# A change to a kernel

A Trainium2 kernel in Tile. Each change is traced through the code before it is run; then its result is given, and at the end why.

## The inputs

From the reference program:

~~~python
D_MODEL = 1024
BATCH = 1
SEQ = 512
DEPTH = 1
CTX_LEN = 256
GRID_W = 64
N_HEADS = 8
HEAD_DIM = 64
D_ATT = N_HEADS * HEAD_DIM
WIN_ROWS_MAX = 8
WIN_COLS = 16
D_CONV = 512
CONV_WIDTH = 31
N_GROUPS = 4
EXPERTS_PER_GROUP = 8
N_EXPERTS = N_GROUPS * EXPERTS_PER_GROUP
TOP_K_IN_GROUP = 2
D_EXPERT = 512
MOE_BLOCK = 128
NORM_EPS = 1e-6
NEG_INF = -1e30
Q0 = 0
K0 = Q0 + D_ATT
V0 = K0 + D_ATT
GLU0 = V0 + D_ATT
GA0 = GLU0 + 2 * D_CONV
GB0 = GA0 + D_MODEL
D_IN = GB0 + D_MODEL
MIX_WIDTH = D_MODEL
POOL_WIDTH = MIX_WIDTH // 2
POOL_WINDOWS = (2, 4, 8, 16)
N_POOL_GROUPS = len(POOL_WINDOWS)
POOL_GROUP_WIDTH = POOL_WIDTH // N_POOL_GROUPS
ATTN_WIDTH = MIX_WIDTH - POOL_WIDTH
N_HEADS_2 = ATTN_WIDTH // HEAD_DIM
IN_WIDTH = POOL_WIDTH + 3 * ATTN_WIDTH + N_HEADS_2
D_FF = 4 * D_MODEL
BLOCK_Q = 128
LN_EPS = 1e-5
NEG_INF_2 = -1e30
ALPHA = float((2.0 * DEPTH) ** 0.25)
BETA = float((8.0 * DEPTH) ** -0.25)
_drawn_inputs = setup_inputs
def setup_inputs(seed=0):
    out = dict(first_inputs(seed))
    for name, value in second_inputs(seed + 1).items():
        if name != "x":
            out[name + "_2"] = value
    return out
def setup_inputs(seed=0):
    import zlib
    import numpy as np
    out = dict(_drawn_inputs(seed))
    spreads = {}
    factors = {'ctx': 2.951,
     'b_mod': 4.598,
     'norm_mix': 8.0,
     'rpb': 8.0,
     'conv_b': 8.0,
     'conv_ln_g': 8.0,
     'conv_ln_b': 8.0,
     'norm_ffn': 3.773,
     'b_router_group': 8.0,
     'b_router_expert': 8.0,
     'final_norm': 2.734,
     'b_f_2': 64.0,
     'pool_scale_2': 3.064,
     'ln2_b_2': 2.667}
    for name, (base, spread) in spreads.items():
        noise = np.random.default_rng([zlib.crc32(name.encode()), seed]).standard_normal(out[name].shape)
        drawn = base * np.exp(spread * noise) if base else spread * noise
        out[name] = __import__('jax').numpy.asarray(drawn.astype(out[name].dtype))
    for name, factor in factors.items():
        out[name] = (out[name] * factor).astype(out[name].dtype)
    return out
~~~

## The kernel

This version passes the check below. Parts that the changes do not touch are left out, as marked.

~~~python
from contextlib import ExitStack
import numpy as np
import concourse.bass as bass
import concourse.tile as tile
from concourse import mybir
from concourse._compat import with_exitstack
F32 = mybir.dt.float32
F32R = mybir.dt.float32r
BF = mybir.dt.bfloat16
I32 = mybir.dt.int32
AF = mybir.ActivationFunctionType
ALU = mybir.AluOpType
AX = mybir.AxisListType
PSUM = bass.MemoryType.PSUM
P = 128
T = 512
D = 1024
KD = D // P
NT = T // P
CTX = 256
HD = 64
FE = 512
NE = 32
NFIX = 4
N_OF = [64] * 4 + [96] + [64] * 14 + [32] * 13
CAP = 64
PASSES = [(0, 1), (2, 3), (20, 21, 22, 23), (5, 6), (7, 8), (24, 25, 26, 27), (9, 10), (11, 12), (4, 19), (13, 14),
          (15, 16), (17, 18), (28, 29, 30, 31)]
N_POOL = 15
N_FT, N_DK, N_R1, N_R2 = 4, 2, 11, 2
IN_H = [f"{nm}{n}" for nm in ("k_", "q_", "u_") for n in range(4)] + [f"m1{f}" for f in range(2, 32)]
N_HALF, N_LAST = 2, 4
MOD_PE = range(4, 8)
N_EARLY, N_PRE = 7, 16
N_KQ, N_V, N_C, N_A, N_M, N_MR, N_G, N_AO = 4, 1, 9, 7, 13, 2, 4, 1
WROW = 8
GRID = 64
NEG = -1e30
ALPHA = float(2.0 ** 0.25)
TAPS = 31
HALO = 15
NW = 23
NH = 6
V_NORM, V_BSH, V_BSC = 0, 8, 16
V_CONVB, V_LNG, V_LNB, V_POOLS = 24, 28, 32, 36
V_C, V_CC, V_CONVW, V_BF = 40, 48, 56, 180
# ... lines 47 to 51 left out
    def cols(at, nm, w, n0, n=P):
        at.append((nm, (KD, n), [(w, 0, KD, n0, n)]))
    def add(at, nm, w, n0, ns):
        for n in ns:
            cols(at, f"{nm}{n}", w, n0 + P * n)
# ... lines 57 to 72 left out
    for hf in range(2):
# ... lines 74 to 85 left out
    for hf in range(2):
# ... lines 87 to 92 left out
def _window(j):
    return (max(2 * j - 1, 0) * 64, min(2 * j + 3, 8) * 64)
class Stream:
    def __init__(self, units, src, load, split, load_ahead, split_ahead):
        self.load, self.split = load, split
        self.la, self.sa = load_ahead, split_ahead
        self.items, self.raw, self.done, self.low = [], {}, {}, []
        at = 0
        for name, shape, _ in units:
            n = shape[0] * shape[1]
            self.items.append((name, list(shape), src[at:at + P * n].rearrange("(p k n) -> p k n", p=P, k=shape[0])))
            at += P * n
        self.nl = self.ns = self.nu = 0
    def loads(self, upto):
        while self.nl < min(upto, len(self.items)):
            self.raw[self.nl] = self.load(*self.items[self.nl])
            self.nl += 1
    def splits(self, upto):
        while self.ns < min(upto, len(self.items)):
            name, shape, _ = self.items[self.ns]
            self.done[name], low = self.split(name, shape, self.raw.pop(self.ns))
            self.low.extend(low)
            self.ns += 1
    def finish(self):
        while self.low:
            self.low.pop(0)()
    def use(self, name):
        assert self.items[self.nu][0] == name
        self.ahead()
        self.finish()
        self.nu += 1
        return self.done.pop(name)
    def ahead(self):
        self.loads(self.nu + 1 + self.sa)
        self.splits(self.nu + 1 + self.sa)
        self.loads(self.nu + 1 + self.la)
@with_exitstack
def body(ctx, tc, a, out, dbg=None):
    nc = tc.nc
    cpool = ctx.enter_context(tc.tile_pool(name="const", bufs=1))
    wpool = ctx.enter_context(tc.tile_pool(name="w", bufs=NW))
    hpool = ctx.enter_context(tc.tile_pool(name="h", bufs=NH))
    spool = ctx.enter_context(tc.tile_pool(name="small", bufs=4))
    pp = ctx.enter_context(tc.tile_pool(name="ps", bufs=8, space=PSUM))
    dpool = ctx.enter_context(tc.tile_pool(name="dram", bufs=1, space=bass.MemoryType.DRAM))
    def slot(shape, name, dt=F32):
        return wpool.tile([P] + list(shape), dt, name=name, tag="w")
    def hslot(shape, name, dt=F32):
        return hpool.tile([P] + list(shape), dt, name=name, tag="h")
    def const(shape, name, dt=F32):
        return cpool.tile([P] + list(shape), dt, name=name)
    def bank(name, shape=(512,), parts=P):
        return pp.tile([parts] + list(shape), F32, name=name, tag="ps")
    def small(shape, name, dt=F32, bufs=None):
        return spool.tile([P] + list(shape), dt, name=name, tag=name, bufs=bufs)
    def tap(name, ap):
        if dbg is not None and name in dbg:
            nc.gpsimd.dma_start(dbg[name], ap)
    mm = nc.tensor.matmul
    tr = nc.tensor.transpose
    V, S, G = nc.vector, nc.scalar, nc.gpsimd
    ld = nc.sync.dma_start
    def copy(engine, dst, src):
        if engine is S:
            S.activation(dst, src, AF.Copy)
        else:
            V.tensor_copy(dst, src)
    def split(src, hi, lo, engine=None):
        copy(engine or S, hi, src)
        V.tensor_tensor(lo, src, hi, op=ALU.subtract)
    def mm3(o, lh, ll, rh, rl, start, stop):
        mm(o, lh, rh, start=start, stop=False, skip_group_check=True)
        mm(o, lh, rl, start=False, stop=False, skip_group_check=True)
        mm(o, ll, rh, start=False, stop=stop, skip_group_check=True)
    def rsqrt(r, v, shape):
        i = small(shape, f"rs_i{shape[0]}", I32, bufs=2)
        t = small(shape, f"rs_t{shape[0]}", bufs=2)
        V.tensor_scalar(i, v.bitcast(I32), 1, None, op0=ALU.logical_shift_right)
        V.tensor_scalar(r.bitcast(I32), i, -1.0, 1597463007.0, op0=ALU.mult, op1=ALU.add)
        for _ in range(3):
            V.tensor_tensor(t, r, r, op=ALU.mult)
            V.scalar_tensor_tensor(t, t, -0.5, v, op0=ALU.mult, op1=ALU.mult)
            V.scalar_tensor_tensor(r, t, 1.5, r, op0=ALU.add, op1=ALU.mult)
    def rsqrt1(r, v, factor):
        i, t, y = small([1], "rs_i", I32, bufs=4), small([1], "rs_t", bufs=4), small([1], "rs_y", bufs=4)
        V.tensor_scalar(i, v.bitcast(I32), 1, None, op0=ALU.logical_shift_right)
        yield
        V.tensor_scalar(y.bitcast(I32), i, -1.0, 1597463007.0, op0=ALU.mult, op1=ALU.add)
        yield
        for c in (3.0, 12.0, 768.0):
            V.scalar_tensor_tensor(t, y, v, y, op0=ALU.mult, op1=ALU.mult)
            yield
            V.scalar_tensor_tensor(y, t, c, y, op0=ALU.subtract, op1=ALU.mult)
            yield
        V.tensor_scalar(r, y, factor / -8192.0, None, op0=ALU.mult)
    def in_turn(gens, rounds=1000):
        while gens and rounds:
            rounds -= 1
            for g in list(gens):
                if next(g, gens) is gens:
                    gens.remove(g)
    def row_scale(r, ss, eps, n):
        V.tensor_scalar(ss, ss, 1.0 / D, eps, op0=ALU.mult, op1=ALU.add)
        rsqrt(r, ss, [n])
    def load_unit(name, shape, src):
        raw = (hslot if np.prod(shape) <= 1024 else slot)(shape, name + "r")
        ld(raw, src)
        return raw
    def split_unit(name, shape, raw):
        if np.prod(shape) <= 1024 and name in IN_H:
            hi, lo, n = hslot(shape, name + "h", F32R), hslot(shape, name + "l", F32R), shape[0]
        elif np.prod(shape) <= 1024:
            both, n = slot([2] + list(shape), name + "p", F32R), shape[0]
            hi, lo = both[:, 0], both[:, 1]
        else:
            hi, lo, n = slot(shape, name + "h", F32R), slot(shape, name + "l", F32R), shape[0] // 2
        low = []
        for i in range(0, shape[0], n):
            z = slice(i, i + n)
            copy(S, hi[:, z], raw[:, z])
            low.append(lambda z=z: V.tensor_tensor(lo[:, z], raw[:, z], hi[:, z], op=ALU.subtract))
        return (hi, lo), low
    units1, units2 = unit_table()
# ... lines 216 to 222 left out
    def load_x(nm):
        xt = [slot([2, D], f"{nm}{i}") for i in range(2)]
        for i in range(2):
            ld(xt[i], a["x_rows"][i])
        return [xt[t // 2][:, t % 2, :] for t in range(NT)]
    xrow = load_x("x")
    def load_mod(ch, half):
        t = slot([4, 512], f"wmod{ch}_{half}")
        ld(t, a["w_mod"][ch, half])
        return t
# ... lines 233 to 241 left out
    V.memset(sil, 0.0)
    th = small([16], "th", bufs=1)
    S.activation(th, vec[:, V_C:V_C + 16], AF.Tanh, scale=0.5)
    V.tensor_scalar(th, th, 1.0, 0.5, op0=ALU.add, op1=ALU.mult)
    V.tensor_tensor(sil[:, :, 0], th[:, 0:8], vec[:, V_C:V_C + 8], op=ALU.mult)
# ... lines 247 to 256 left out
    def norm_rows(rws, c0):
        n = len(rws)
        for i, r in enumerate(rws):
            if i % 2:
                V.scalar_tensor_tensor(tmp[:, 1], r, 1.0, r, op0=ALU.mult, op1=ALU.mult,
                                       accum_out=ss[:, c0 + i:c0 + i + 1])
            else:
                S.activation(tmp[:, 0], r, AF.Square, accum_out=ss[:, c0 + i:c0 + i + 1])
        row_scale(rstd[:, c0:c0 + n], ss[:, c0:c0 + n], 1e-6, n)
        for i, r in enumerate(rws):
            V.tensor_scalar(r, r, rstd[:, c0 + i:c0 + i + 1], None, op0=ALU.mult)
    def tr_rows(rws, c0, dst):
        for i, xn in enumerate(rws):
            for g in range(2):
                ps = bank(f"xtr{c0 + i}_{g}", (4, P))
                for b in range(4):
                    tr(ps[:, b, :], xn[:, (4 * g + b) * P:(4 * g + b + 1) * P], ident)
                copy((S, V)[g], dst(i, g), ps)
    mcol, A1, pcol = {}, {}, {}
# ... lines 276 to 289 left out
    def mod_done(half):
        mcol[half] = const([2, 4, 2], f"mcol{half}")
        for n in range(2):
            c0 = (V_BSH, V_BSC)[n] + 4 * half
            V.tensor_tensor(mcol[half][:, n], pcol[half][:, n],
                            vec[:, c0:c0 + 4].unsqueeze(2).to_broadcast([P, 4, 2]), op=ALU.add)
        A1[half] = const([4, 2], f"A1{half}")
        c0 = V_NORM + 4 * half
        V.scalar_tensor_tensor(A1[half], mcol[half][:, 1], 1.0,
                               vec[:, c0:c0 + 4].unsqueeze(2).to_broadcast([P, 4, 2]), op0=ALU.add, op1=ALU.mult)
    norm_rows(xrow[0:2], 0)
    norm_rows(xrow[2:4], 2)
    tr_rows(xrow[0:2], 0, lambda i, g: xnT[g][:, :, i * P:(1 + i) * P])
    mod_cols(0)
    tr_rows(xrow[2:4], 2, lambda i, g: xnT[g][:, :, (2 + i) * P:(3 + i) * P])
    mod_cols(2)
    mod_done(0)
    hT_h = [slot([4, T], f"hTh{g}", F32R) for g in range(2)]
    hT_l = [slot([4, T], f"hTl{g}", F32R) for g in range(2)]
    def modulated(half):
        hs = [tmp2[:, k // 2, 512 * (k % 2):512 * (k % 2) + 512] for k in range(4)]
        for k in range(6):
            if k < 4:
                V.tensor_scalar(hs[k], xnT[half][:, k, :], A1[half][:, k, 0:1], mcol[half][:, 0, k, 0:1],
                                op0=ALU.mult, op1=ALU.add)
                copy(S, hT_h[half][:, k, :], hs[k])
            if k > 1:
                V.tensor_tensor(hT_l[half][:, k - 2, :], hs[k - 2], hT_h[half][:, k - 2, :], op=ALU.subtract)
            if k == 2:
                yield
    def HT(k, sl=slice(None)):
        return hT_h[k // 4][:, k % 4, sl], hT_l[k // 4][:, k % 4, sl]
    ws.splits(1)
    m_ = modulated(0)
    next(m_)
    ws.finish()
    for _ in m_:
        pass
    ws.splits(2)
    ws.finish()
    def proj_cols(w, c, ps, ks=range(KD), ctxs=False):
        for k in ks:
            lh, ll = w[0][:, k, c * P:(c + 1) * P], w[1][:, k, c * P:(c + 1) * P]
            rh, rl = (hc[0][:, k, :], hc[1][:, k, :]) if ctxs else HT(k)
            mm3(ps, lh, ll, rh, rl, k == 0, k == KD - 1)
    def seq(ap):
        return ap.rearrange("p (r h c) -> p h r c", r=8, h=8)
    def blk(ap):
        return ap.rearrange("p (h r c) -> p h r c", h=8, r=8)
    u = slot([4, T], "u")
    cacc = slot([4, T], "cacc")
    def conv_steps(i):
        for n in range(TAPS):
# ... lines 343 to 346 left out
            if n == 0:
                V.tensor_scalar(cacc[:, i, :], u[:, i, :], w1, vec[:, V_CONVB + i:V_CONVB + i + 1],
                                op0=ALU.mult, op1=ALU.add)
            else:
                V.scalar_tensor_tensor(cacc[:, i, lo_:hi_], u[:, i, lo_ + d:hi_ + d], w1, cacc[:, i, lo_:hi_],
                                       op0=ALU.mult, op1=ALU.add)
            yield
    conv = [iter(())]
    def conv_run(n):
        while n and conv:
            if next(conv[0], 0) == 0:
                conv.pop(0)
            else:
                n -= 1
    def glu(i, pg, pa):
        s_ = tmp[:, i % 2, 512:1024]
        S.activation(s_, pg, AF.Tanh, scale=0.5)
        V.scalar_tensor_tensor(s_, s_, 1.0, pa, op0=ALU.add, op1=ALU.mult)
        S.activation(seq(u[:, i, :]), blk(s_), AF.Copy)
        conv.append(conv_steps(i))
# ... lines 367 to 369 left out
    def glu_01(ks):
        for n in range(2):
            for k in ks:
                for c in range(2):
                    proj_cols(wg_a[n], c, pss[2 * c + n], (k,))
# ... lines 375 to 383 left out
    for _ in modulated(1):
# ... lines 385 to 393 left out
    def ends():
        for g in range(2):
            for z, src in enumerate((hT_h[g], hT_l[g])):
                for e in range(2):
                    copy(S, hE[:, z, 4 * g:4 * g + 4, 64 * e:64 * e + 64], src[:, :, 448 * e:448 * e + 64])
# ... lines 399 to 416 left out
    def k_proj(i):
        w = ws.use(f"k{i}")
        ps = bank(f"k{i}")
        proj_cols(w, 0, ps)
        copy(S, kT[:, i, :], ps)
        yield
        ps = bank(f"kc{i}", (CTX,))
        proj_cols(w, 0, ps, ctxs=True)
        copy(S, kcT[:, i, :], ps)
        yield
    def q_proj(i):
        w = ws.use(f"q{i}")
        ps = bank(f"q{i}")
        proj_cols(w, 0, ps)
        S.activation(qT[:, i, :], ps, AF.Copy, scale=0.125)
        yield
    def chain(gens):
        for g in gens:
            yield from g
    ends()
    for _ in chain([k_proj(0), k_proj(1), q_proj(0), q_proj(1)]):
# ... lines 438 to 473 left out
        def C(n):
            sl = st[n][0]
            for s in range(2):
                ch = chunks(n, s)
                pt = bank(f"pt{n}{s}", (4, P))
                for i, (c0, _, _) in enumerate(ch):
                    tr(pt[:, i, :], sl[:, s, c0:c0 + P], ident)
                copy(S, sl[:, 2 + s, 0:P * len(ch)], pt[:, 0:len(ch), :].rearrange("p a b -> p (a b)"))
# ... lines 482 to 508 left out
    def AT(k):
        return ats[k // 2][:, 0, k % 2, :], ats[k // 2][:, 1, k % 2, :]
    biases = {}
    def load_bias(hp):
        biases[hp] = slot([2, NBIAS], f"bias{hp}")
        ld(biases[hp], a["bias"][hp])
# ... lines 515 to 522 left out
        for at, keys in ((slice(c_loc, c_loc + nl), kT[:, hp, lo_:hi_]), (slice(c_ctx, c_ctx + CTX), kcT[:, hp, :])):
# ... lines 524 to 562 left out
    def s_done(hp, ps):
        split(ps, *AT(hp))
# ... lines 565 to 567 left out
    def CV(k):
        return cv[0][:, k, :], cv[1][:, k, :]
# ... lines 570 to 606 left out
    def mod_load(n, half):
        if n < len(mod_todo):
            nm, c = mod_todo[n]
            mod_w[n, half] = load_mod(mod_of[nm] + c, half)
# ... lines 611 to 663 left out
    def mod_run(n):
        for _ in range(n):
            if next(modr, 0) == 0:
                return
    sgs = [None] * 4
    def gate_proj(i):
        if i % 2 == 0:
            sgs[i // 2] = slot([4, T], f"sg{i // 2}")
        for z, nm in enumerate(("ga", "gb")):
            w = ws.use(f"{nm}{i}")
            ps = bank(f"{nm}{i}")
            proj_cols(w, 0, ps)
            S.activation(sgs[i // 2][:, 2 * z + i % 2, :], ps, AF.Tanh, scale=0.5)
            yield
    fill = chain([k_proj(2), k_proj(3), q_proj(2), q_proj(3)] + [gate_proj(i) for i in range(6)])
    def s_work(n):
        next(fill, 0)
        if n < N_C:
            conv_run(N_A)
        elif n == N_C:
            conv_run(200)
            tap("conv", cacc)
        elif n < N_C + 5:
            conv_ln(n - N_C - 1)
        if n >= N_M:
            mod_run(N_MR)
    attention(16, (s_mm, s_bias, -1.0), s_chunks, s_done, s_work, ws)
    for _ in fill:
# ... lines 692 to 699 left out
        for _ in gate_proj(i):
            mod_run(N_G)
    zts = [None] * 4
    def ZT(k, sl=slice(None)):
        return tuple(zts[k // 2][:, n + k % 2, sl] for n in (0, 2))
# ... lines 705 to 735 left out
    LE, LG = const([NT, 32], "LE"), const([NT, 4], "LG")
# ... lines 737 to 750 left out
    def b_logits():
        for k in range(KD):
            mm(pbl, bT[:, k * P:(k + 1) * P], wr[:, k, :], start=(k == 0), stop=(k == KD - 1))
        V.tensor_tensor(blr, pbl, br, op=ALU.add)
    lgs = bank("lgs", (NT, 36))
    def out_mm(t, hf, g):
        if g == 0:
            ops[t, hf] = bank(f"o{t}{hf}"), hslot([2, 512], f"or{t}{hf}")
        if t == 0:
            wos[hf, g] = ws.use(f"wo{hf}{g}")
        w = wos[hf, g]
        for kk in range(4):
            k = 4 * g + kk
            mm3(ops[t, hf][0], *ZT(k, slice(t * P, (t + 1) * P)), w[0][:, kk, :], w[1][:, kk, :], k == 0, k == KD - 1)
    def out_row(t, hf):
        cs = slice(512 * hf, 512 * hf + 512)
        ps, r = ops[t, hf]
        V.tensor_tensor(r[:, 0], ps, bc["g1"][:, cs], op=ALU.mult)
        V.tensor_tensor(xrow[t][:, cs], xrow[t][:, cs], r[:, 0], op=ALU.add)
        S.activation(r[:, 0], xrow[t][:, cs], AF.Square, accum_out=ss2[:, hf, t:t + 1])
    def out_tr(t, hf):
        ps = bank(f"xT{t}{hf}")
        for b in range(4):
            tr(ps[:, b * P:(b + 1) * P], xrow[t][:, (4 * hf + b) * P:(4 * hf + b + 1) * P], ident)
        copy(S, ops[t, hf][1][:, 1], ps)
    def out_lg(t, hf):
        r = ops.pop((t, hf))[1]
        for k in range(4):
            mm(lgs[:, t], r[:, 1, k * P:(k + 1) * P], wrA[:, 4 * hf + k, :], start=(t + hf + k == 0),
               stop=(hf + k == 4), skip_group_check=True)
    def out_scale(t):
        r = rs2[:, t:t + 1]
        V.tensor_scalar(ss2[:, 0, t:t + 1], ss2[:, 0, t:t + 1], ss2[:, 1, t:t + 1], D * 1e-6, op0=ALU.add, op1=ALU.add)
        yield
        yield from rsqrt1(r, ss2[:, 0, t:t + 1], 32.0)
    def out_logits(t):
        r = rs2[:, t:t + 1]
        V.scalar_tensor_tensor(LE[:, t], lgs[:, t, 0:32], r, blr[:, 0:32], op0=ALU.mult, op1=ALU.add)
        V.scalar_tensor_tensor(LG[:, t], lgs[:, t, 32:36], r, blr[:, 32:36], op0=ALU.mult, op1=ALU.add)
    def y_rows(t, wait):
        hi, lo = yh[t // 2][:, t % 2], yl[t // 2][:, t % 2]
        S.activation(hi, xrow[t], AF.Copy, scale=rs2[:, t:t + 1])
        for _ in range(wait):
            yield
        V.scalar_tensor_tensor(lo, xrow[t], rs2[:, t:t + 1], hi, op0=ALU.mult, op1=ALU.subtract)
        yield
# ... lines 797 to 799 left out
    X = const([11, 32], "X")
# ... lines 801 to 803 left out
    def over(ap, n):
        return ap.unsqueeze(1).to_broadcast([P, NT, n])
    class Route:
        def __init__(self, t0, t1):
            self.t0, self.t1, self.n = t0, t1, t1 - t0
            self.buf, self.at = hslot([1024], f"rtmp{t0}"), 0
        def tile(self, w):
            c = self.at
            self.at += self.n * w
            return self.buf[:, c:c + self.n * w]
        def b(self, ap, m):
            return ap.unsqueeze(2).to_broadcast([P, ap.shape[1], m])
        def rows(self, ap):
            return ap.unsqueeze(1)
        def first(self, oh, val, top, m):
# ... lines 819 to 825 left out
            idx = self.tile(j // self.n)
# ... lines 827 to 830 left out
        def choose(self):
# ... lines 832 to 834 left out
            self.gm, self.m1, self.m2 = self.tile(1), self.tile(4), self.tile(4)
            self.goh, self.o1, self.o2, em = self.tile(4), self.tile(32), self.tile(32), self.tile(32)
# ... lines 837 to 853 left out
        def ranks(self):
            ts = slice(self.t0, self.t1)
            for t in range(self.t0, self.t1):
                for s in range(t):
                    mm(prk[:, t, :], cb[:, P:2 * P], asb[:, s, :], start=(s == 0), stop=False, skip_group_check=True)
                mm(prk[:, t, :], cb[:, 0:P], asb[:, t, :], start=(t == 0), stop=True, skip_group_check=True)
                mm(pcn, cb[:, P:2 * P], asb[:, t, :], start=(t == 0), stop=(t == NT - 1), skip_group_check=True)
        def rank(self):
            ts = slice(self.t0, self.t1)
            V.scalar_tensor_tensor(rank[:, ts, :], prk[:, ts, :], 1.0, asb[:, ts, :], op0=ALU.add, op1=ALU.mult)
        def gates(self):
# ... lines 865 to 867 left out
            eg, gs, d, den = self.tile(4), self.tile(1), self.tile(4), self.tile(4)
# ... lines 869 to 885 left out
    most = const([1], "most", I32)
# ... lines 887 to 890 left out
    def expert_half(t, nm, hf, e):
        src = a[{"g": "w_exp_gate", "u": "w_exp_up", "d": "w_exp_down"}[nm]]
        if isinstance(e, int):
            ld(t, src[e, hf])
        else:
            ld(t, src[bass.ds(e, 1), hf].rearrange("o p k f -> p (o k) f"))
    def load_experts(n):
        for _ in range(min(n, len(wq))):
            p, nm, hf = wq.pop(0)
            if p not in e_at:
                e_at[p] = p if p < NFIX else nc.sync.value_load(permi[0:1, p:p + 1], min_val=0, max_val=NE - 1)
            t = slot([2, D] if nm == "d" else [4, FE], f"w{nm}{p}{hf}")
            expert_half(t, nm, hf, e_at[p])
            we[p, nm, hf] = t
    def order_experts():
# ... lines 906 to 936 left out
        for q in range(4):
            V.tensor_copy(X[:, q:10:4, :], ps[q][:, 0:3 if q < 2 else 2])
        V.tensor_tensor(cnt, cnt, X[:, 10, :], op=ALU.subtract)
        V.reduce_max(col[:, 0:1], cnt, axis=AX.X)
        V.tensor_copy(most, col[:, 0:1])
        yield
    Db = hslot([2, 512], "Db", F32R)
    xT = slot([KD, 256], "xT")
    Cr = hslot([512], "Cr", F32R)
    mts = hslot([2, 512], "mt")
    mt = [mts[:, 0], mts[:, 1], mts[:, 1]]
    yb = [hslot([D], f"yb{n}", F32R) for n in range(2)]
    Dq = Db.rearrange("p a (t e) -> p (a t) e", t=2)
    def parts(i):
        ps_ = PASSES[i]
        if len({N_OF[p] for p in ps_}) > 1:
            out_, c = [], 0
            for p in ps_:
                out_.append((c, N_OF[p], slice(p, p + 1)))
                c += N_OF[p]
            return out_
        assert all(b == a + 1 for a, b in zip(ps_, ps_[1:]))
        return [(0, N_OF[ps_[0]], slice(ps_[0], ps_[-1] + 1))]
    def col_of(i):
        ps_ = PASSES[i]
        return slice(ps_[0], ps_[-1] + 1, ps_[1] - ps_[0])
    def places(quad, ts=range(NT)):
        for t in ts:
            for h in range(min(2, len(PASSES) - 2 * quad)):
                for c0, w, c in parts(2 * quad + h):
                    m = c.stop - c.start
                    V.tensor_tensor(Dq[:, t, P * h + c0:P * h + c0 + m * w].rearrange("p (m w) -> p m w", m=m),
                                    cst[:, C_IOTA + 1:C_IOTA + 1 + w].unsqueeze(1).to_broadcast([P, m, w]),
                                    rank[:, t, c].unsqueeze(2).to_broadcast([P, m, w]), op=ALU.is_equal)
    def dispatch(quad, ts=range(NT), pss=None, ks=range(KD)):
        for k in ks:
            if k % 2 == 0 and ts[0] == 0:
                pss[k // 2] = bank(f"px{quad}{k // 2}", (2, 256))
            ps = pss[k // 2]
            for t in ts:
                rhs = Dq[:, t]
                for n, h_ in enumerate((yh, yl)):
                    mm(ps[:, k % 2], h_[t // 2][:, t % 2, k * P:(k + 1) * P], rhs, start=(k % 2 + t + n == 0),
                       stop=(t == NT - 1 and n == 1), skip_group_check=True)
            if k % 2 and ts[-1] == NT - 1:
                for z in range(2):
                    h2_cols(xT, ps[:, z], k - 1 + z)
    def h2_cols(dst, ps, k):
        if k % 2:
            V.tensor_scalar(dst[:, k, :], ps, ABc[:, 0, k:k + 1], ABc[:, 1, k:k + 1], op0=ALU.mult, op1=ALU.add)
        else:
            S.activation(dst[:, k, :], ps, AF.Identity, scale=ABc[:, 0, k:k + 1], bias=ABc[:, 1, k:k + 1])
    def swiglu(pG, pU, act, t_):
        S.activation(t_, pG, AF.Tanh, scale=0.5)
        V.scalar_tensor_tensor(t_, t_, 1.0, pG, op0=ALU.add, op1=ALU.mult)
        V.tensor_tensor(act, t_, pU, op=ALU.mult)
    def transposed(act, aT, nm):
        pa = bank(f"pa{nm}")
        for k in range(4):
            tr(pa[:, k * P:(k + 1) * P], act[:, k * P:(k + 1) * P], ident)
        copy(S, aT, pa)
    def scale_y(ps, gsl, y, cs, yf):
        V.scalar_tensor_tensor(yf, ps, gsl, bc["g2"][:, cs], op0=ALU.mult, op1=ALU.mult)
        split(yf, y[0][:, cs], y[1][:, cs])
    def combine(C, y, nm, t, hf):
        cs = slice(512 * hf, 512 * hf + 512)
        ps = bank(f"pf{nm}{t}{hf}")
        mm(ps, C[:, t * P:(t + 1) * P], y[0][:, cs], start=True, stop=False)
        mm(ps, C[:, t * P:(t + 1) * P], y[1][:, cs], start=False, stop=True)
        V.tensor_tensor(xrow[t][:, cs], xrow[t][:, cs], ps, op=ALU.add)
    halves = [(t, hf) for t in range(NT) for hf in range(2)]
    before = None
    px, rts = {}, {}
    for hf in range(2):
        for t in range(NT):
# ... lines 1012 to 1027 left out
            if t < 3:
# ... lines 1029 to 1033 left out
                if t == 2:
                    rts[0].ranks()
                    rts[0].rank()
                    in_turn(steps, N_R1)
                    places(0, (0,))
                    yr = y_rows(2, 1)
                    next(yr)
                else:
                    in_turn(steps)
            else:
                load_experts(N_PRE - N_EARLY)
                out_tr(3, 1)
                in_turn(steps + [yr])
                rts[1].ranks()
                dispatch(0, (0,), px, range(4, KD))
# ... lines 1049 to 1053 left out
                places(0, (1,))
                in_turn([sc])
            tap(f"xmid{t}", xrow[t])
    out_lg(3, 1)
    dispatch(0, (1,), px)
# ... lines 1059 to 1061 left out
    next(yr)
    in_turn([rb.choose()])
    rb.ranks()
    rb.rank()
    places(0, range(2, 4))
    next(yr)
    order = order_experts()
    next(order)
    dispatch(0, (2,), px)
    dispatch(0, (3,), px)
    for r_ in (rts[0], rts[1], rb):
        r_.gates()
    tap("gate", gate); tap("rank", rank)
    def products(ps, lhs, rhs, i, start, stop):
        w = min(N_OF[p] for p in PASSES[i])
        c = 0
        for p in PASSES[i]:
            for c in range(c, c + N_OF[p], w):
                mm(ps[c:c + w], lhs[:, c:c + w], rhs(p), start=start, stop=stop, skip_group_check=True)
            c += w
    last = len(PASSES) - 1
    for i, ps_ in enumerate(PASSES):
        quad, pr_ = divmod(i, 2)
        nw = len(ps_)
        pG, pU = bank(f"pG{i}"), bank(f"pU{i}")
        for nm, ps in (("g", pG), ("u", pU)):
            for hf in range(2):
                for kk in range(4):
                    k = 4 * hf + kk
                    products(ps, xT[:, k, 128 * pr_:128 * pr_ + 128], lambda p: we[p, nm, hf][:, kk, :], i,
                             k == 0, k == KD - 1)
                if i == 0 and (nm, hf) in (("g", 1), ("u", 0)):
                    next(order)
                load_experts(nw)
        act, t_, aT = mt
        swiglu(pG, pU, act, t_)
        pgs, pC = bank(f"pgs{i}", (4,)), bank(f"pC{i}")
        for t in range(NT):
            d_ = Dq[:, t, P * pr_:P * pr_ + P].bitcast(F32)
            mm(pgs[:, 0:nw], d_, gate[:, t, col_of(i)], start=(t == 0), stop=(t == NT - 1))
            tr(pC[:, t * P:(t + 1) * P], d_, ident)
        nxt = pr_ == 1 and i < last
        if nxt:
            places(quad + 1)
        if i:
            for th_ in halves:
                combine(Cr, yb, i, *th_)
        gsl = small([1], "gsl", bufs=2)
        c = 0
        for s, p in enumerate(ps_):
            V.tensor_copy(gsl[c:c + N_OF[p]], pgs[c:c + N_OF[p], s:s + 1])
            c += N_OF[p]
        copy(S, Cr, pC)
        transposed(act, aT, i)
        if nxt:
            dispatch(quad + 1, pss={})
        pys = [bank(f"py{i}{hf}") for hf in range(2)]
        for hf, k in [(hf, k) for hf in range(2) for k in range(4)] if i < last else [
                (hf, k) for k2 in (0, 2) for hf in range(2) for k in (k2, k2 + 1)]:
            cs = slice(512 * hf, 512 * hf + 512)
            products(pys[hf], aT[:, k * P:(k + 1) * P], lambda p: we[p, "d", k // 2][:, k % 2, cs], i, k == 0, k == 3)
            if k == 3:
                scale_y(pys[hf], gsl, yb, cs, mt[hf])
        for p in ps_:
            for nm in "gud":
                for hf in range(2):
                    del we[p, nm, hf]
        load_experts(2 * nw)
    with tc.If(nc.values_load(most[0:1, 0:1], min_val=0, max_val=T) > CAP):
        om = slot([2048], "om")
        fl_ = om[:, 0:512].rearrange("p (a b) -> p a b", a=4)
        fb, fi, fe, fw = (fl_[:, n, :] for n in range(4))
        for b in range(4):
            V.tensor_scalar(fb.rearrange("p (e b) -> p e b", b=4)[:, :, b], cnt, float(CAP + P * b), None, op0=ALU.is_gt)
        V.memset(fe, 1.0)
        V.tensor_tensor_scan(fi, fe, fb, 0.0, op0=ALU.mult, op1=ALU.add)
        nit = om[:, 512:514]
        nit_i = const([1], "nit_i", I32)
        V.tensor_copy(nit_i, fi[:, P - 1:P])
        V.tensor_tensor(fi, fi, fb, op=ALU.mult)
        lists = om[:, 544:576].rearrange("p (a b) -> p a b", a=2)
        for i_ in range(16):
            V.tensor_scalar(fw, fi, float(i_ + 1), None, op0=ALU.is_equal)
            V.tensor_tensor(fe, fw, cst[:, C_EOF:C_EOF + P], op=ALU.mult)
            V.reduce_sum(lists[:, 0, i_:i_ + 1], fe, axis=AX.X)
            V.tensor_tensor(fe, fw, cst[:, C_IOTA:C_IOTA + P], op=ALU.mult)
            V.reduce_sum(lists[:, 1, i_:i_ + 1], fe, axis=AX.X)
        V.scalar_tensor_tensor(lists[:, 1, :], lists[:, 0, :], -4.0, lists[:, 1, :], op0=ALU.mult, op1=ALU.add)
        V.tensor_scalar(lists[:, 1, :], lists[:, 1, :], float(P), float(CAP + 1), op0=ALU.mult, op1=ALU.add)
        V.memset(nit[:, 0:1], 0.0)
        with tc.For_i(0, nc.values_load(nit_i[0:1, 0:1], min_val=0, max_val=16), 1):
            sel = om[:, 576:608].rearrange("p (a b) -> p a b", a=2)
            ev = om[:, 608:610]
            ei = const([1], "oei", I32)
            for n in range(2):
                V.tensor_scalar(sel[:, n, :], cst[:, C_IOTA:C_IOTA + 16], nit[:, 0:1], None, op0=ALU.is_equal)
# ... lines 1158 to 1166 left out
            V.tensor_copy(ei, rg[:, 9:10])
            e_reg = nc.sync.value_load(ei[0:1, 0:1], min_val=0, max_val=NE - 1)
            ow = {}
            for nm in "gud":
                for hf in range(2):
                    ow[nm, hf] = slot([2, D] if nm == "d" else [4, FE], f"o{nm}{hf}")
                    expert_half(ow[nm, hf], nm, hf, e_reg)
            V.tensor_tensor(ev[:, 1:2], ev[:, 1:2], rg[:, 10:11], op=ALU.add)
            V.tensor_scalar(rg[:, 0:4], rg[:, 0:4], ev[:, 1:2], None, op0=ALU.subtract)
            Do = slot([NT, P], "oD", F32R)
            for t in range(NT):
# ... lines 1178 to 1198 left out
            gsl = om[:, 684:685]
            V.tensor_copy(gsl, pgs)
            oC = slot([512], "oC", F32R)
            copy(S, oC, pC)
            oy = [slot([D], f"oy{n}", F32R) for n in range(2)]
            for hf in range(2):
                cs = slice(512 * hf, 512 * hf + 512)
                ps = bank(f"opy{hf}")
                for k in range(4):
                    mm(ps, omt[:, 2, k * P:(k + 1) * P], ow["d", k // 2][:, k % 2, cs], start=(k == 0), stop=(k == 3))
                scale_y(ps, gsl, oy, cs, omt[:, hf])
            for th_ in halves:
                combine(oC, oy, "o", *th_)
    ws2 = Stream(units2, a["stream2"], load_unit, split_unit, 2, 1)
    ws2.loads(2)
    fn = slot([D], "fn")
    ld(fn, a["final_norm"].to_broadcast([P, D]))
    ws2.splits(1)
    ss3, rs3 = const([2, NT], "ss3"), const([NT], "rs3")
    xn3 = [slot([2, D], f"xn3{i}") for i in range(2)]
    junk = slot([512], "junk")
    def final_scale(t):
        V.tensor_scalar(ss3[:, 0, t:t + 1], ss3[:, 0, t:t + 1], ss3[:, 1, t:t + 1], D * 1e-6, op0=ALU.add, op1=ALU.add)
        yield
        yield from rsqrt1(rs3[:, t:t + 1], ss3[:, 0, t:t + 1], 32.0)
    for hf in range(2):
        for t in range(NT):
            combine(Cr, yb, "last", t, hf)
            S.activation(junk, xrow[t][:, 512 * hf:512 * hf + 512], AF.Square, accum_out=ss3[:, hf, t:t + 1])
    xh = [slot([4, T], f"x2h{g}", F32R) for g in range(2)]
    xl = [slot([4, T], f"x2l{g}", F32R) for g in range(2)]
    xf = hslot([2, T], "xf")
    pxs = {}
    def final_tr(k, ts):
        if ts[0] == 0:
            pxs[k] = bank(f"x2tr{k}")
        for t in ts:
            tr(pxs[k][:, t * P:(t + 1) * P], xn3[t // 2][:, t % 2, k * P:(k + 1) * P], ident)
        if ts[-1] == NT - 1:
            f_ = xf[:, k % 2]
            S.activation(seq(f_), blk(pxs[k]), AF.Copy, scale=vec[:, V_FN + k:V_FN + k + 1])
            split(f_, xh[k // 4][:, k % 4, :], xl[k // 4][:, k % 4, :], V)
    for n in range(2):
        in_turn([final_scale(2 * n + i) for i in range(2)])
        V.tensor_scalar(xn3[n][:, 0], xrow[2 * n], rs3[:, 2 * n:2 * n + 1], None, op0=ALU.mult)
        S.activation(xn3[n][:, 1], xrow[2 * n + 1], AF.Copy, scale=rs3[:, 2 * n + 1:2 * n + 2])
        tap(f"x3{2*n}", xrow[2 * n]); tap(f"x3{2*n+1}", xrow[2 * n + 1])
        if n == 0:
            ws2.finish()
            for k in range(N_FT):
                final_tr(k, (0, 1))
    for k in range(N_FT):
        final_tr(k, (2, 3))
    for k in range(N_FT, KD):
        final_tr(k, range(NT))
    for t in range(NT):
        V.tensor_tensor(xrow[t], xn3[t // 2][:, t % 2], fn, op=ALU.mult)
    def XT(k, sl=slice(None)):
        return xh[k // 4][:, k % 4, sl], xl[k // 4][:, k % 4, sl]
    def proj2(w, c, ps, ks=range(KD)):
        for k in ks:
            cs = slice(c * P, (c + 1) * P)
            mm3(ps, w[0][:, k, cs], w[1][:, k, cs], *XT(k), k == 0, k == KD - 1)
    qk2 = {nm: slot([4, T], f"{nm}2T") for nm in "kq"}
    def kq_proj(nm, i):
        w = ws2.use(f"{nm}_{i}")
        ps = bank(f"p2{nm}{i}")
        proj2(w, 0, ps, range(4))
        yield
        proj2(w, 0, ps, range(4, KD))
        S.activation(qk2[nm][:, i, :], ps, AF.Copy, scale=1.0 if nm == "k" else -0.125)
        yield
    def u_proj(i):
        w = ws2.use(f"u_{i}")
        ps = bank(f"p2u{i}")
        proj2(w, 0, ps, range(4))
        yield
        proj2(w, 0, ps, range(4, KD))
        copy(S, pt_[:, 2 + i % 2, :], ps)
        u_done.append(i)
        yield
    pf = bank("pf", (T,), 8)
    w, ps = ws2.use("k_0"), bank("p2k0")
    for k in range(KD):
        proj2(w, 0, ps, (k,))
        mm3(pf, wfs[:, 0, k], wfs[:, 1, k], *XT(k), k == 0, k == KD - 1)
    S.activation(qk2["k"][:, 0, :], ps, AF.Copy)
    flt = slot([4, T], "fl")
    f0, f1, f2, f3 = (flt[0:8, n, :] for n in range(4))
    cfd = dpool.tile([8, T], F32, name="cfd")
    cfb = [slot([4, T], f"cfb{i}") for i in range(2)]
    def forget():
        V.tensor_scalar(f0, pf, vec[0:8, V_BF:V_BF + 1], None, op0=ALU.add)
        V.scalar_tensor_tensor(f1, f0, -1.0, f0, op0=ALU.mult, op1=ALU.max)
        S.activation(f1, f1, AF.Exp, scale=-1.0)
        yield
        V.tensor_scalar(f0, f0, 0.0, None, op0=ALU.min)
        V.tensor_scalar(f2, f1, 1.0, None, op0=ALU.add)
        S.activation(f3, f2, AF.Ln)
        yield
        V.tensor_tensor(f0, f0, f3, op=ALU.subtract)
        V.scalar_tensor_tensor(f1, f2, -1.0, f1, op0=ALU.add, op1=ALU.subtract)
        S.activation(f3, f3, AF.Exp, scale=-1.0)
        V.tensor_tensor(f1, f1, f3, op=ALU.mult)
        V.tensor_tensor(f0, f0, f1, op=ALU.add)
        V.memset(f1, 1.0)
        V.tensor_tensor_scan(f2, f1, f0, 0.0, op0=ALU.mult, op1=ALU.add)
        tap("cf", f2)
        yield
    fg = forget()
    for nm, i in (("k", 1), ("q", 0), ("q", 1)):
        for _ in kq_proj(nm, i):
# ... lines 1311 to 1318 left out
    for g in range(4):
        w = ws2.use(f"v{g}")
        if g == 1:
            ld(cfd, f2)
# ... lines 1323 to 1332 left out
    def CC(k, sl=slice(None)):
        return ccs[k // 4][:, k % 4, sl], ccs[2 + k // 4][:, k % 4, sl]
# ... lines 1335 to 1337 left out
    def f_mm(n, pss):
        hp, j = divmod(n, 4)
        qs = slice(j * P, (j + 1) * P)
        nk = P * (j + 1)
        for s in range(2):
            pr = slice(s * HD, s * HD + HD)
            mm(pss[s][:, 0:nk], qk2["q"][pr, hp, qs], qk2["k"][pr, hp, 0:nk], start=True, stop=False,
               skip_group_check=True)
        for s in range(2):
            mm(pss[s][:, qs], idb, mkb, start=False, stop=True, skip_group_check=True)
        return nk
    def f_bias(n, s, ps, sb, mx):
        hp, j = divmod(n, 4)
        h = 2 * hp + s
        nk = P * (j + 1)
        V.scalar_tensor_tensor(sb[:, 0:nk], ps[:, 0:nk], cq[:, j, h:h + 1], cfb[h // 4][:, h % 4, 0:nk],
                               op0=ALU.add, op1=ALU.add)
        V.tensor_reduce(mx[:, 0:1], sb[:, 0:nk], axis=AX.X, op=ALU.min)
    def f_chunks(n, s):
        hp, j = divmod(n, 4)
        h = 2 * hp + s
        return [(P * i, slice(0, P), v2[:, i, h * HD:(h + 1) * HD]) for i in range(j + 1)]
    def f_done(hp, ps):
        hi, lo = CC(4 + hp)
        S.activation(blk(hi), seq(ps), AF.Copy)
        V.tensor_tensor(blk(lo), seq(ps), blk(hi), op=ALU.subtract)
    fill = []
    pool_r = slot([4, T], "pool_r", F32R)
# ... lines 1366 to 1369 left out
    def pool(g):
# ... lines 1371 to 1374 left out
        for n in range(g + 1):
            dst = pt_[:, n % 2, :]
            d1 = 2 ** n
            V.tensor_tensor(dst[:, d1:], src[:, d1:], src[:, 0:T - d1], op=ALU.add)
            S.activation(dst[:, 0:d1], src[:, 0:d1], AF.Copy)
            src = dst
            if n % 2:
                yield
        V.tensor_tensor(src[:, 0:16], src[:, 0:16], cst[:, C_RCNT + 16 * g:C_RCNT + 16 * g + 16], op=ALU.mult)
        V.scalar_tensor_tensor(src, src, 1.0 / 2 ** (g + 1), u_, op0=ALU.mult, op1=ALU.subtract)
        hi, lo = pool_r[:, 2, :], pool_r[:, 3, :]
        split(src, hi, lo)
        yield
        ps = bank(f"pp{g}")
        mm3(ps, pool_r[:, 0, g * P:(g + 1) * P], pool_r[:, 1, g * P:(g + 1) * P], hi, lo, True, True)
        S.activation(blk(src), seq(ps), AF.Copy, scale=vec[:, V_POOLS + g:V_POOLS + g + 1])
        split(src, *CC(g))
        yield
    wos, o2 = {}, {}
    def o2_mm(t, hf, ks):
        if ks[0] == 4:
            o2[t, hf] = bank(f"o2{t}{hf}")
        for k in ks:
            if (hf, k // 4) not in wos:
                wos[hf, k // 4] = ws2.use(f"wo{hf}{k // 4}")
            w = wos[hf, k // 4]
            mm3(o2[t, hf], *CC(k, slice(t * P, (t + 1) * P)), w[0][:, k % 4, :], w[1][:, k % 4, :], k == 4, k == 0)
    def o2_early():
        for ks in ((4, 5, 6), (3, 2)):
            for t in range(2):
                o2_mm(t, 0, ks)
            yield
# ... lines 1407 to 1410 left out
    def f_work(n):
        next(fill2, 0)
        next(pools, 0)
        if n > N_POOL:
            next(pools, 0)
    attention(16, (f_mm, f_bias, -1.0), f_chunks, f_done, f_work, ws2)
    for _ in chain([fill2, pools]):
        pass
    tap("q2", qk2["q"]); tap("k2", qk2["k"]); tap("v2", v2)
    if dbg is not None and "cc" in dbg:
        for z in range(8):
# ... lines 1422 to 1427 left out
    def moments(row, mv, st, hf):
        V.bn_stats(st[:, hf, :], row[:, hf * 512:(hf + 1) * 512])
        if hf:
            V.bn_aggr(mv[:, 0:2], st)
            V.tensor_scalar(mv[:, 1:2], mv[:, 1:2], 1e-5, None, op0=ALU.add)
            for _ in rsqrt1(mv[:, 2:3], mv[:, 1:2], 1.0):
                pass
    def residual(t, hf, ps, mv, st):
        cs = slice(512 * hf, 512 * hf + 512)
        V.scalar_tensor_tensor(xrow[t][:, cs], xrow[t][:, cs], ALPHA, ps, op0=ALU.mult, op1=ALU.add)
        moments(xrow[t], mv, st, hf)
    bh = [slot([4, T], f"bh{g}", F32R) for g in range(2)]
    bl = [slot([4, T], f"bl{g}", F32R) for g in range(2)]
    bf = slot([4, 256], "bf")
    def ln1_cols(h):
        ts = slice(256 * h, 256 * h + 256)
        for k in range(KD):
            ps = bank(f"btr{h}{k}", (2, P))
            for t in range(2):
                tr(ps[:, t, :], xrow[2 * h + t][:, k * P:(k + 1) * P], ident)
            f_ = bf[:, k % 4]
            S.activation(f_, ps, AF.Identity, scale=vec[:, V_L1G + k:V_L1G + k + 1],
                         bias=vec[:, V_L1B + k:V_L1B + k + 1])
            split(f_, bh[k // 4][:, k % 4, ts], bl[k // 4][:, k % 4, ts], V)
    sts = {}
    for t, hf in ((0, 0), (1, 0), (0, 1), (1, 1), (2, 0), (2, 1), (3, 0), (3, 1)):
# ... lines 1454 to 1465 left out
    rl = slot([4, T], "rl")
    def mlp1(w, ps, ts):
        for k in range(KD):
            mm3(ps[:, ts], w[0][:, k, :], w[1][:, k, :], bh[k // 4][:, k % 4, ts], bl[k // 4][:, k % 4, ts],
                k == 0, k == KD - 1)
    def square_relu(f, ps):
        r = rl[:, f % 4]
        S.activation(r, ps, AF.Relu)
        V.tensor_tensor(hid[f // 4][:, f % 4, :], r, r, op=ALU.mult)
# ... lines 1475 to 1496 left out
    def split_hid(i):
        if i < 16:
            hs[i] = slot([2, 2, T], f"hs{i}", F32R)
            h = hid[i // 2][:, 2 * (i % 2):2 * (i % 2) + 2, :]
            split(h, hs[i][:, 0], hs[i][:, 1])
    acc = [[bank(f"acc{t}{hf}") for hf in range(2)] for t in range(NT)]
    def mlp2(i, t, hf):
        ts, cs = slice(t * P, (t + 1) * P), slice(512 * hf, 512 * hf + 512)
        for z in range(2):
            mm3(acc[t][hf], hs[i][:, 0, z, ts], hs[i][:, 1, z, ts], w2s[i][0][:, z, cs], w2s[i][1][:, z, cs],
                i + z == 0, i == 15 and z == 1)
# ... lines 1508 to 1518 left out
        for hf in range(2):
# ... lines 1520 to 1522 left out
        for hf in range(2):
# ... lines 1524 to 1546 left out
def _pc(v):
    return np.asarray(v, np.float32).reshape(-1, P).T
def order_rows(x):
    return np.ascontiguousarray(x.reshape(8, 8, 8, -1).transpose(1, 0, 2, 3).reshape(T, -1))
# ... lines 1551 to 1553 left out
    def pieces(w, n):
        return np.ascontiguousarray(w.reshape(n, P, -1).transpose(1, 0, 2))
# ... lines 1556 to 1589 left out
    for at, part in zip((B_0, B_M, B_3), parts):
# ... lines 1591 to 1609 left out
def kernel(**inputs):
# ... lines 1611 to 1615 left out
    for name, x in packed.items():
        arrays[f"in_{name}_dram"] = x
        aps[name] = nc.dram_tensor(f"in_{name}_dram", x.shape, mybir.dt.from_np(x.dtype),
                                   kind="ExternalInput").ap()
    out = nc.dram_tensor("out_0_dram", (T, D), F32, kind="ExternalOutput").ap()
# ... lines 1621 to 1626 left out
~~~

## The check

Each version is built for the chip and then run in the instruction-level simulator with its race detector on. The run must end, and the outputs must be finite and agree with the reference within bounds. A version can fail by a data race, a semaphore race, a deadlock, NaN or inf, wrong values, a read of memory that it has not written, or a refusal by the build. The simulator fills memory that was never written with NaN and refuses most reads of bytes that still belong to an earlier tile. Tile gives a tile its slot at its first write; tiles of one tag take their slots in the order in which the code first writes them, while other ready work may be reordered; a deadlock over slots is found when the kernel is built.

## Change 1, to the kernel above

~~~diff
--- before.py
+++ after.py
@@ -169,10 +169,16 @@
         t = small(shape, f"rs_t{shape[0]}", bufs=2)
         V.tensor_scalar(i, v.bitcast(I32), 1, None, op0=ALU.logical_shift_right)
         V.tensor_scalar(r.bitcast(I32), i, -1.0, 1597463007.0, op0=ALU.mult, op1=ALU.add)
+        for _ in rsqrt_steps(r, v, t):
+            pass
+    def rsqrt_steps(r, v, t):
         for _ in range(3):
             V.tensor_tensor(t, r, r, op=ALU.mult)
+            yield
             V.scalar_tensor_tensor(t, t, -0.5, v, op0=ALU.mult, op1=ALU.mult)
+            yield
             V.scalar_tensor_tensor(r, t, 1.5, r, op0=ALU.add, op1=ALU.mult)
+            yield
     def rsqrt1(r, v, factor):
         i, t, y = small([1], "rs_i", I32, bufs=4), small([1], "rs_t", bufs=4), small([1], "rs_y", bufs=4)
         V.tensor_scalar(i, v.bitcast(I32), 1, None, op0=ALU.logical_shift_right)
@@ -1081,6 +1087,8 @@
             c += w
     last = len(PASSES) - 1
     for i, ps_ in enumerate(PASSES):
+        if i == 2:
+            above = nc.values_load(most[0:1, 0:1], min_val=0, max_val=T)
         quad, pr_ = divmod(i, 2)
         nw = len(ps_)
         pG, pU = bank(f"pG{i}"), bank(f"pU{i}")
@@ -1127,7 +1135,7 @@
                 for hf in range(2):
                     del we[p, nm, hf]
         load_experts(2 * nw)
-    with tc.If(nc.values_load(most[0:1, 0:1], min_val=0, max_val=T) > CAP):
+    with tc.If(above > CAP):
         om = slot([2048], "om")
         fl_ = om[:, 0:512].rearrange("p (a b) -> p a b", a=4)
         fb, fi, fe, fw = (fl_[:, n, :] for n in range(4))
@@ -1217,17 +1225,21 @@
     ss3, rs3 = const([2, NT], "ss3"), const([NT], "rs3")
     xn3 = [slot([2, D], f"xn3{i}") for i in range(2)]
     junk = slot([512], "junk")
-    def final_scale(t):
-        V.tensor_scalar(ss3[:, 0, t:t + 1], ss3[:, 0, t:t + 1], ss3[:, 1, t:t + 1], D * 1e-6, op0=ALU.add, op1=ALU.add)
-        yield
-        yield from rsqrt1(rs3[:, t:t + 1], ss3[:, 0, t:t + 1], 32.0)
-    for hf in range(2):
-        for t in range(NT):
-            combine(Cr, yb, "last", t, hf)
-            S.activation(junk, xrow[t][:, 512 * hf:512 * hf + 512], AF.Square, accum_out=ss3[:, hf, t:t + 1])
+    def final_scale(ts):
+        v, r = ss3[:, 0, ts], rs3[:, ts]
+        i, t = small([2], "rs_i2", I32, bufs=2), small([2], "rs_t2", bufs=2)
+        V.tensor_tensor(v, v, ss3[:, 1, ts], op=ALU.add)
+        yield
+        V.tensor_scalar(v, v, 1.0 / D, 1e-6, op0=ALU.mult, op1=ALU.add)
+        yield
+        V.tensor_scalar(i, v.bitcast(I32), 1, None, op0=ALU.logical_shift_right)
+        yield
+        V.tensor_scalar(r.bitcast(I32), i, -1.0, 1597463007.0, op0=ALU.mult, op1=ALU.add)
+        yield
+        yield from rsqrt_steps(r, v, t)
     xh = [slot([4, T], f"x2h{g}", F32R) for g in range(2)]
     xl = [slot([4, T], f"x2l{g}", F32R) for g in range(2)]
-    xf = hslot([2, T], "xf")
+    xf = slot([2, T], "xf")
     pxs = {}
     def final_tr(k, ts):
         if ts[0] == 0:
@@ -1238,19 +1250,36 @@
             f_ = xf[:, k % 2]
             S.activation(seq(f_), blk(pxs[k]), AF.Copy, scale=vec[:, V_FN + k:V_FN + k + 1])
             split(f_, xh[k // 4][:, k % 4, :], xl[k // 4][:, k % 4, :], V)
+    def final_half(t, hf):
+        combine(Cr, yb, "last", t, hf)
+        S.activation(junk, xrow[t][:, 512 * hf:512 * hf + 512], AF.Square, accum_out=ss3[:, hf, t:t + 1])
+    def final_rows(t):
+        xn = xn3[t // 2][:, t % 2]
+        if t % 2:
+            S.activation(xn, xrow[t], AF.Copy, scale=rs3[:, t:t + 1])
+        else:
+            V.tensor_scalar(xn, xrow[t], rs3[:, t:t + 1], None, op0=ALU.mult)
+        tap(f"x3{t}", xrow[t])
+    def final_halves(todo):
+        for th_ in todo:
+            final_half(*th_)
+            yield
+            yield
+            yield
+    for _ in final_halves([(t, 0) for t in range(NT)] + [(0, 1), (1, 1), (2, 1)]):
+        pass
+    in_turn([final_halves([(3, 1)]), final_scale(slice(0, 2))])
     for n in range(2):
-        in_turn([final_scale(2 * n + i) for i in range(2)])
-        V.tensor_scalar(xn3[n][:, 0], xrow[2 * n], rs3[:, 2 * n:2 * n + 1], None, op0=ALU.mult)
-        S.activation(xn3[n][:, 1], xrow[2 * n + 1], AF.Copy, scale=rs3[:, 2 * n + 1:2 * n + 2])
-        tap(f"x3{2*n}", xrow[2 * n]); tap(f"x3{2*n+1}", xrow[2 * n + 1])
+        if n:
+            in_turn([final_scale(slice(2, 4))])
+        for t in (2 * n, 2 * n + 1):
+            final_rows(t)
         if n == 0:
-            ws2.finish()
             for k in range(N_FT):
                 final_tr(k, (0, 1))
     for k in range(N_FT):
         final_tr(k, (2, 3))
-    for k in range(N_FT, KD):
-        final_tr(k, range(NT))
+    ws2.finish()
     for t in range(NT):
         V.tensor_tensor(xrow[t], xn3[t // 2][:, t % 2], fn, op=ALU.mult)
     def XT(k, sl=slice(None)):
@@ -1280,6 +1309,8 @@
     pf = bank("pf", (T,), 8)
     w, ps = ws2.use("k_0"), bank("p2k0")
     for k in range(KD):
+        if k + N_FT < KD:
+            final_tr(k + N_FT, range(NT))
         proj2(w, 0, ps, (k,))
         mm3(pf, wfs[:, 0, k], wfs[:, 1, k], *XT(k), k == 0, k == KD - 1)
     S.activation(qk2["k"][:, 0, :], ps, AF.Copy)
~~~

### Trace

1. The hunks, in order.
- `rsqrt` loses its inner loop to a generator `rsqrt_steps(r, v, t)`, which yields after each of nine Vector operations.
- `above = nc.values_load(most...)` is read at pass 2, and the `If` after the passes uses `above`.
- `final_scale` now takes a slice of two rows, with tiles `rs_i2` and `rs_t2` (tags in `small`, bufs 2). The loop of last combines is removed.
- `xf` moves from tag "h" to tag "w".
- `final_half`, `final_rows` and `final_halves` are added. The combines run for seven halves, then (3,1) alternates with the scale of rows 0-1.
- `ws2.finish()` moves behind `final_tr(k, (2, 3))`. The transposes of k = 4..7 move into the `k_0` projection loop, touching banks of tag "ps", `xf`, `xh` and `xl`.

2. `rsqrt_steps`. It is defined after `rsqrt` in the same scope, and the first call of `rsqrt` is through `norm_rows`, far below, so the name is bound. `for _ in rsqrt_steps(r, v, t): pass` drains it, giving the same nine instructions in the same order. The first norm is unchanged.

3. `most` read early: is it written by pass 2? Its writer is `V.tensor_copy(most, col[:, 0:1])` in `order_experts`, followed by a yield. The calls are one `next(order)` before the dispatches, then at i = 0 one for ("g", 1) and one for ("u", 0). No later pass calls it, and the loop body is printed whole. Part of the generator is left out, but the previous code read `most` after those same three calls, with no further call anywhere, so the set of writes before the read is the same at i = 2 as at the end. Nothing printed writes `most` again. The value is therefore current.

4. Can the early load block an engine in a cycle? Each engine that loads waits for the Vector copy. That copy depends on the rank counts and on work of pass 0, all earlier in program order than the load. No work after the load is needed by it. The loaded value is kept as a value rather than rewritten by hand, and each later `value_load` of `permi` makes its own. One more value stays alive for eleven passes; the printed lines show no register count near a limit.

5. `final_scale(slice(0, 2))`: are the values right? Before: 32/sqrt(s0 + s1 + 1024e-6). Now v = (s0 + s1)/1024 + 1e-6, and r is 1/sqrt(v), which is the same number because sqrt(1024) = 32. The start is `i*-1 + 1597463007` and three steps of t = r*r, t = t*(-0.5)*v, r = (t + 1.5)*r, the form already used for the first norm. Shapes: `ss3[:, 0, ts]` is [P, 2], contiguous, `rs3[:, ts]` is [P, 2], `i` and `t` are [P, 2]. All are Vector operands in SBUF.

6. Do tags `rs_i2` and `rs_t2` clash? `small(shape, f"rs_i{shape[0]}", I32, bufs=2)` with n = 2 from `norm_rows` gives the same name, shape, dtype and bufs. Two earlier uses, two more here; every use ends by its last step, so slots come free and no space is added.

7. Are the sums complete before the scale? The drained list is (0,0), (1,0), (2,0), (3,0), (0,1), (1,1), (2,1); so `ss3[:, 0:2, 0:2]` has all four writes traced before `final_scale(slice(0, 2))` starts. `in_turn` then traces (3,1) and the first scale operation, alternating; `final_halves` has three yields, the scale thirteen, and `in_turn` ends only when both are exhausted, well below 1000 rounds. The Scalar accumulator there writes `ss3[:, 1, 3]`, disjoint from columns 0 and 1. For n = 1, `final_scale(slice(2, 4))` follows (2,0), (3,0), (2,1) and (3,1). All eight halves occur once.

8. `final_rows`: t = 0 and 2 on Vector, 1 and 3 on Scalar, into `xn3[t // 2][:, t % 2]`, as before. The transposes of rows 0, 1 follow rows 0, 1; `final_tr(k, (2, 3))` follows rows 2, 3. `V.tensor_tensor(xrow[t], xn3..., fn)` is now traced before the transposes of k = 4..7, but those read `xn3`, which it does not write, and `xrow` has no later reader wanting the old value.

9. Are columns ready in the `k_0` loop? At k = 0, `final_tr(4)` runs, then `proj2` reads `XT(0)`, written earlier by k = 0. At k = 3, `final_tr(7)`. At k = 4, `XT(4)` was written in trip 0; at k = 7, `XT(7)` in trip 3. From k = 4 on, the guard `k + N_FT < KD` is false. Every column is written before it is read, and Tile adds the waits from the traced accesses.

10. PSUM. `pf` and `p2k0` are open groups while `x2tr5` to `x2tr7` are written; each tile has its own bank, so a transpose clearing a bank's bits touches neither accumulation, which is the zero-region rule of the Trainium skill's PSUM page. Order of first writes: `x2tr4`, `p2k0`, `pf`, `x2tr5`, ... Each transpose bank is evacuated by a Scalar copy that needs no bank, so eight slots suffice. Earlier, `x2tr0` to `x2tr3` are held over the second scale, which needs no bank, and all combines have already been traced.

11. Tag "h", six slots of 4 KiB. Before the combines: `Cr`, `yb0`, `yb1`, `k_0r`, `k_1r`, `k_0h` make six. `k_0l` is first written at `finish`, after the combines release three. Does anything else of tag "h" need a slot between? Only `xf` did, and it has left. At `ws2.use("k_0")`: `k_1h`, then the next raw, then `k_1l`. If that raw is q_0's, live are `k_0h`, `k_0l`, `k_1r`, `k_1h`, `q_0r`, `k_1l`: six. `k_0r` is free after `finish`. With `xf` still in "h" across the loop this would have been seven, and it is not. The unit table is left out; the order k, k, q follows from the uses.

12. Tag "w", 23 slots of 8 KiB; `xf` at 4 KiB does not raise the maximum. Live near it: `xrow` 2, `fn` 1, `xn3` 2, `junk` 1, `xh` 2, `xl` 2, `xf` 1: eleven, plus any left-out long-lived tiles. The expert weights, `yh`, `yl` and `xT` end with the passes and the `If` after them. `xf`'s first write waits only for tiles whose work precedes it, and its last use needs `xn3`, a bank and `xh`/`xl`, none of them behind a later "w" tile. A cycle does not arise.

13. The rotation `xf[:, k % 2]`: `split(..., V)` for k reads it before the Scalar write for k + 2, a tracked dependency. The moved `finish` still precedes the reads of `k_0l`, and `use` would call it in any case.

14. Weighing: no step ends in a fault. The riskiest new access is the projection reading columns while transposes still fill later ones, closed by `final_tr(k + N_FT, range(NT))` standing four trips ahead; next is the slot order of tag "h", closed by `xf = slot([2, T], "xf")`. The forecast is that this version passes.

Verdict before the run: it passes the check (chance of passing: 89 in 100).

### Result

The version passed the check.

## Why change 1 passed

A near version deadlocked:

~~~text
DeadlockException: Deadlock detected!
Tile k_1l_6909 (needed by I-6913, InstTensorTensor from kernel.py::207) is waiting for a slot of tag 'h' of pool 'h' (bufs=6); all of that tag's slots are held by k_0h_6779, k_0l_6780, k_1h_6908, k_1r_6775, q_0r_6911, xf_6791.
If the tiles on a line above must be live at the same time, raise bufs= for their tag or give some of them another tag.
  line 1624, in kernel: with tile.TileContext(nc) as tc:
~~~

From that version to this one (the hunks that bear on the fault; 2 others are left out):

~~~diff
--- before.py
+++ after.py
@@ -1214,11 +1226,19 @@
     xn3 = [slot([2, D], f"xn3{i}") for i in range(2)]
     junk = slot([512], "junk")
-    def final_scale(t):
-        V.tensor_scalar(ss3[:, 0, t:t + 1], ss3[:, 0, t:t + 1], ss3[:, 1, t:t + 1], D * 1e-6, op0=ALU.add, op1=ALU.add)
-        yield
-        yield from rsqrt1(rs3[:, t:t + 1], ss3[:, 0, t:t + 1], 32.0)
+    def final_scale(ts):
+        v, r = ss3[:, 0, ts], rs3[:, ts]
+        i, t = small([2], "rs_i2", I32, bufs=2), small([2], "rs_t2", bufs=2)
+        V.tensor_tensor(v, v, ss3[:, 1, ts], op=ALU.add)
+        yield
+        V.tensor_scalar(v, v, 1.0 / D, 1e-6, op0=ALU.mult, op1=ALU.add)
+        yield
+        V.tensor_scalar(i, v.bitcast(I32), 1, None, op0=ALU.logical_shift_right)
+        yield
+        V.tensor_scalar(r.bitcast(I32), i, -1.0, 1597463007.0, op0=ALU.mult, op1=ALU.add)
+        yield
+        yield from rsqrt_steps(r, v, t)
     xh = [slot([4, T], f"x2h{g}", F32R) for g in range(2)]
     xl = [slot([4, T], f"x2l{g}", F32R) for g in range(2)]
-    xf = hslot([2, T], "xf")
+    xf = slot([2, T], "xf")
     pxs = {}
     def final_tr(k, ts):
~~~

The easiest break was in tag "h", which has six slots. `ws2.use("k_0")` calls `ahead()`, which writes `k_1h` and loads `q_0r`; `finish()` then writes `k_1l`. Still live are `k_0h` and `k_0l` (the projection reads them next), `k_1r` (read by the subtraction that writes `k_1l`) and `q_0r`. With `k_1h` and `k_1l` that is six, the whole tag.

The change moves `final_tr` for k = 4..7 behind that `use`, so `xf` stays needed across it. In tag "h" it would be a seventh tile. `xf = slot([2, T], "xf")` puts it in tag "w" instead.

The near version has `xf = hslot([2, T], "xf")`. Its message says `k_1l_6909` waits while `k_0h`, `k_0l`, `k_1h`, `k_1r`, `q_0r` and `xf_6791` hold all six: the same six, with `xf` where `k_1l` should be. The rule is in the message: tiles live together need that many slots.

The kernel before the change also had `xf` in "h". It was protected because `for k in range(N_FT, KD): final_tr(k, range(NT))` stood before `ws2.use("k_0")`, so the last use of `xf` came before `k_1l` was written.

The trace in hindsight. The forecast was right. Step 11 decided it: it counted six live tiles and a seventh with `xf`, and the near version's message lists exactly those names. Step 11's order k, k, q was inferred with the unit table left out; the names `k_1l` and `q_0r` in the message bear it out. Step 6's "Two earlier uses" counts printed calls only. Step 12's total was left open for unprinted long-lived tiles, and step 3 leaned on a partly left-out `order_experts`; the pass settles both for this build and simulator run. Nothing here was run on a chip.

To carry over. When a tile's last uses are moved behind a call that prefetches and splits weights, count all tiles of its tag live at that call's last first-write, the moved tile included, against `bufs`.
